# A change to a kernel

A Trainium2 kernel in Tile. Each change is traced through the code before it is run; then its result is given, and at the end why.

## The inputs

From the reference program:

~~~python
D_MODEL = 1024
BATCH = 1
SEQ = 512
DEPTH = 1
D_MIX = D_MODEL
ATT_WIDTH = D_MIX // 2
SSM_WIDTH = D_MIX - ATT_WIDTH
ATT_HEAD_DIM = 64
ATT_V_DIM = 2 * ATT_HEAD_DIM
ATT_HEADS = ATT_WIDTH // ATT_V_DIM
Q_BLOCK = 128
SSM_GROUP = 16
SSM_GROUPS = SSM_WIDTH // SSM_GROUP
SSM_STATE = 64
DT_MIN = 1e-3
DT_MAX = 1e-1
D_FF = 2816
D_IN = 3 * ATT_WIDTH + SSM_WIDTH
EPS = 1e-6
kernel_name = "hybrid_diffattn_s5_macaron_layer"
~~~

The reference program's inputs, by name, type and shape:

~~~text
x: float32 [1, 512, 1024]
ff1_pre_g: float32 [1, 1024]
ff1_w_gate: float32 [1, 1024, 2816]
ff1_w_up: float32 [1, 1024, 2816]
ff1_w_down: float32 [1, 2816, 1024]
ff1_post_g: float32 [1, 1024]
mix_pre_g: float32 [1, 1024]
w_in: float32 [1, 1024, 2048]
lambda_q1: float32 [1, 64]
lambda_k1: float32 [1, 64]
lambda_q2: float32 [1, 64]
lambda_k2: float32 [1, 64]
attn_subln_g: float32 [1, 128]
ssm_a_re: float32 [1, 32, 64]
ssm_a_im: float32 [1, 32, 64]
ssm_log_dt: float32 [1, 32]
ssm_b_re: float32 [1, 32, 64, 16]
ssm_b_im: float32 [1, 32, 64, 16]
ssm_c_re: float32 [1, 32, 16, 64]
ssm_c_im: float32 [1, 32, 16, 64]
ssm_d: float32 [1, 512]
ssm_w_glu: float32 [1, 512, 512]
ssm_b_glu: float32 [1, 512]
ssm_norm_g: float32 [1, 512]
w_out: float32 [1, 1024, 1024]
mix_post_g: float32 [1, 1024]
ff2_pre_g: float32 [1, 1024]
ff2_w_gate: float32 [1, 1024, 2816]
ff2_w_up: float32 [1, 1024, 2816]
ff2_w_down: float32 [1, 2816, 1024]
ff2_post_g: float32 [1, 1024]
~~~

## The kernel

This version passes the check below.

~~~python
from contextlib import ExitStack
import concourse.bass as bass
import concourse.tile as tile
from concourse import mybir
from concourse.masks import make_causal_mask, make_identity
from concourse._compat import with_exitstack
F32 = mybir.dt.float32
F32R = mybir.dt.float32r
BF16 = mybir.dt.bfloat16
I32 = mybir.dt.int32
AF = mybir.ActivationFunctionType
ALU = mybir.AluOpType
AX = mybir.AxisListType
P = 128
SEQ, DM, FF = 512, 1024, 2816
NT = SEQ // P
KD = DM // P
NF = FF // P
HEADS, HD, VD = 4, 64, 128
GROUPS, STATE, CH = 32, 64, 16
SW = GROUPS * CH
GP = GROUPS // 2
TC = 8
NC = SEQ // TC
EPS = 1e-6
LAM_INIT = 0.2
MASK = -1e30
STEPS = 3
PSLOTS = 8
@with_exitstack
def hybrid_layer(
    ctx: ExitStack,
    tc: tile.TileContext,
    x, ff1_pre_g, ff1_w_gate, ff1_w_up, ff1_w_down, ff1_post_g,
    mix_pre_g, w_in, lambda_q1, lambda_k1, lambda_q2, lambda_k2, attn_subln_g,
    ssm_a_re, ssm_a_im, ssm_log_dt, ssm_b_re, ssm_b_im, ssm_c_re, ssm_c_im,
    ssm_d, ssm_w_glu, ssm_b_glu, ssm_norm_g, w_out, mix_post_g,
    ff2_pre_g, ff2_w_gate, ff2_w_up, ff2_w_down, ff2_post_g,
    out,
):
    nc = tc.nc
    act, dve, pool, pe, sp = nc.scalar, nc.vector, nc.gpsimd, nc.tensor, nc.sync
    const = ctx.enter_context(tc.tile_pool(name="const", bufs=1))
    ring = ctx.enter_context(tc.tile_pool(name="ring", bufs=4))
    heap = ctx.enter_context(tc.tile_pool(name="heap", bufs=15))
    gains = ctx.enter_context(tc.tile_pool(name="gains", bufs=2))
    tmp = ctx.enter_context(tc.tile_pool(name="tmp", bufs=6))
    small = ctx.enter_context(tc.tile_pool(name="small", bufs=1))
    psum = ctx.enter_context(tc.tile_pool(name="psum", bufs=4, space=bass.MemoryType.PSUM))
    dram = ctx.enter_context(tc.tile_pool(name="dram", bufs=1, space=bass.MemoryType.DRAM))
    def page(shape, dtype=F32, name="page"):
        return heap.tile(shape, dtype, tag="page", name=name)
    def scratch(shape, dtype=F32, name="scratch"):
        return tmp.tile(shape, dtype, tag="scratch", name=name)
    def tiny(n, name="tiny", bufs=None, dtype=F32):
        return small.tile([P, n], dtype, tag=f"{name}{n}", name=name, bufs=bufs)
    def bank(tag="m", name="bank"):
        return psum.tile([P, 512], F32, tag=tag, name=name)
    ident = const.tile([P, P], F32, name="ident")
    make_identity(nc, ident)
    identb = const.tile([P, P], BF16, name="identb")
    pool.tensor_copy(identb, ident)
    cmask = const.tile([P, P], BF16, name="cmask")
    make_causal_mask(nc, cmask, MASK)
    mhalf = const.tile([P, 1], F32, name="mhalf")
    pool.memset(mhalf, -0.5)
    x_sb = [const.tile([P, DM], F32, name=f"x{t}") for t in range(NT)]
    for t in range(NT):
        act.dma_start(out=x_sb[t], in_=x[0, t * P:(t + 1) * P, :])
    def gain_row(g, n, name):
        tl = gains.tile([P, n], F32, tag="gain", name=name)
        pool.dma_start(out=tl, in_=g[0:1, 0:n].broadcast_to([P, n]))
        return tl
    def split(raw, wh, wl):
        act.copy(wh, raw)
        dve.tensor_tensor(wl, raw, wh.bitcast(F32), ALU.subtract)
    def weights(src, shape):
        raw = ring.tile(shape, F32, tag="raw", name="raw", bufs=3)
        sp.dma_start(out=raw, in_=src)
        wh = ring.tile(shape, F32R, tag="wh", name="wh")
        wl = ring.tile(shape, F32R, tag="wl", name="wl")
        split(raw, wh, wl)
        return wh, wl
    def mm3(ps, a, b, start, stop):
        pe.matmul(ps, a[0], b[0], start=start, stop=False)
        pe.matmul(ps, a[0], b[1], start=False, stop=False)
        pe.matmul(ps, a[1], b[0], start=False, stop=stop)
    def rsqrt_of(parts, eps):
        r = tiny(1, "rinv", bufs=8)
        if len(parts) == 2:
            s = tiny(1, "ssum", bufs=8)
            pool.tensor_tensor(s, parts[0], parts[1], ALU.add)
        else:
            s = parts[0]
        pool.tensor_scalar(r, s, eps, None, ALU.add)
        pool.tensor_tensor(r, r, mhalf, ALU.pow)
        return r
    def sum_sq(src, scale):
        junk = scratch(list(src.shape), BF16, "junk")
        s = tiny(1, "ss", bufs=12)
        act.activation(junk, src, AF.Square, scale=scale, accum_out=s)
        return s
    class Normed:
        def __init__(self, gain):
            self.g = gain_row(gain, DM, "pre_g")
            self.hi = [page([P, 4, SEQ], F32R, "xn_hi") for _ in range(2)]
            self.lo = [page([P, 4, SEQ], F32R, "xn_lo") for _ in range(2)]
        def tile(self, t):
            xt = x_sb[t]
            ss = [sum_sq(xt[:, h * 512:(h + 1) * 512], 1.0 / 32) for h in range(2)]
            r = rsqrt_of(ss, EPS)
            for h in range(2):
                xs = scratch([P, 512], F32, "xs")
                cs = slice(h * 512, (h + 1) * 512)
                dve.scalar_tensor_tensor(xs, xt[:, cs], r, self.g[:, cs], ALU.mult, ALU.mult)
                ps = bank(name="ps_xn")
                for k in range(4):
                    pe.transpose(ps[:, k * P:(k + 1) * P], xs[:, k * P:(k + 1) * P], ident)
                pv = ps.rearrange("p (k t) -> p k t", k=4)
                hi = self.hi[h][:, :, t * P:(t + 1) * P]
                act.copy(hi, pv)
                dve.tensor_tensor(self.lo[h][:, :, t * P:(t + 1) * P], pv, hi.bitcast(F32), ALU.subtract)
        def get(self, k, a=0, b=SEQ):
            return self.hi[k // 4][:, k % 4, a:b], self.lo[k // 4][:, k % 4, a:b]
    def col_weights(w, c0):
        return weights(w[0, :, c0:c0 + P].rearrange("(k p) c -> p k c", p=P), [P, KD, P])
    def col_mm(ps, w, xn, a, b):
        for k in range(KD):
            mm3(ps[:, a:b], (w[0][:, k, :], w[1][:, k, :]), xn.get(k, a, b), k == 0, k == KD - 1)
    def row_products(lhs, w, nf, c0, last, done, hooks={}):
        acc = [bank("acc", "acc") for _ in range(NT)]
        units = {}
        def rhs(f):
            if f // 2 not in units:
                src = w[0, (f // 2) * 256:(f // 2) * 256 + 256, c0:c0 + 512]
                units[f // 2] = weights(src.rearrange("(f p) c -> p f c", p=P), [P, 2, 512])
            u = units[f // 2]
            return u[0][:, f % 2, :], u[1][:, f % 2, :]
        def step(f, t):
            hi, lo = lhs(f)
            ts = slice(t * P, (t + 1) * P)
            mm3(acc[t], (hi[:, ts], lo[:, ts]), rhs(f), f == 0, f == nf - 1)
        for f in range(nf - last):
            for t in range(NT):
                step(f, t)
            if f in hooks:
                hooks[f]()
        for t in range(NT):
            for f in range(nf - last, nf):
                step(f, t)
            done(t, acc[t])
    def out_block(lhs, w, nf, last, gain, half, finished, hooks={}):
        g = gain_row(gain, DM, "post_g")
        keep = page([P, NT, 512], F32, "half0")
        ss0 = {}
        sc, eps = (1.0 / 16, 4 * EPS) if half else (1.0 / 32, EPS)
        def done0(t, ps):
            ss0[t] = sum_sq(ps, sc)
            dve.tensor_tensor(keep[:, t, :], ps, g[:, 0:512], ALU.mult)
        def done1(t, ps):
            ss1 = sum_sq(ps, sc)
            r = rsqrt_of([ss0[t], ss1], eps)
            h1 = scratch([P, 512], F32, "h1")
            dve.tensor_tensor(h1, ps, g[:, 512:1024], ALU.mult)
            dve.scalar_tensor_tensor(x_sb[t][:, 0:512], keep[:, t, :], r, x_sb[t][:, 0:512], ALU.mult, ALU.add)
            dve.scalar_tensor_tensor(x_sb[t][:, 512:1024], h1, r, x_sb[t][:, 512:1024], ALU.mult, ALU.add)
            finished(t)
        row_products(lhs, w, nf, 0, last, done0)
        row_products(lhs, w, nf, 512, last, done1, hooks)
    def gate_up(xn, w_gate, w_up, tick=None):
        h = {}
        def finish(f, ps_g, ps_u):
            if f % 2 == 0:
                h[f // 2] = page([P, 2, 2, SEQ], F32R, "h")
            sg = scratch([P, SEQ], F32, "sg")
            act.activation(sg, ps_g, AF.Silu)
            hf = scratch([P, SEQ], F32, "hf")
            dve.tensor_tensor(hf, sg, ps_u, ALU.mult)
            hi, lo = h[f // 2][:, f % 2, 0, :], h[f // 2][:, f % 2, 1, :]
            act.copy(hi, hf)
            dve.tensor_tensor(lo, hf, hi.bitcast(F32), ALU.subtract)
        lead = 2
        first = []
        for f in range(lead):
            for w in (w_gate, w_up):
                first.append((bank("acc", "ps_gu"), col_weights(w, f * P)))
        for a, b in ((0, 256), (256, 512)):
            for ps, wu in first:
                col_mm(ps, wu, xn, a, b)
        for f in range(lead):
            finish(f, first[2 * f][0], first[2 * f + 1][0])
        for f in range(lead, NF):
            pair = []
            for w in (w_gate, w_up):
                ps = bank("acc", "ps_gu")
                col_mm(ps, col_weights(w, f * P), xn, 0, SEQ)
                pair.append(ps)
                if tick:
                    tick()
            finish(f, *pair)
        return lambda f: (h[f // 2][:, f % 2, 0, :], h[f // 2][:, f % 2, 1, :])
    def horner(z, coefs, n, name):
        acc = tiny(n, name)
        dve.tensor_scalar(acc, z, coefs[0], coefs[1], ALU.mult, ALU.add)
        for c in coefs[2:]:
            dve.tensor_tensor(acc, acc, z, ALU.mult)
            dve.tensor_scalar(acc, acc, c, None, ALU.add)
        return acc
    MAGIC = 12582912.0
    def round_to_int(z, scale, n):
        k = tiny(n, "rk")
        dve.tensor_scalar(k, z, scale, None, ALU.mult)
        dve.tensor_scalar(k, k, MAGIC, None, ALU.add)
        dve.tensor_scalar(k, k, MAGIC, None, ALU.subtract)
        return k
    def reduced(z, k, parts, n):
        r = tiny(n, "rr")
        src = z
        for c in parts:
            dve.scalar_tensor_tensor(r, k, -c, src, ALU.mult, ALU.add)
            src = r
        return r
    def exp_rows(o, z, n):
        y = tiny(n, "ey")
        dve.tensor_scalar(y, z, 175.0, -174.0, ALU.min, ALU.max)
        dve.tensor_scalar(y, y, 0.5, None, ALU.mult)
        k = round_to_int(y, 1.4426950408889634, n)
        r = reduced(y, k, (0.693359375, -2.12194440e-4), n)
        p = horner(r, (1.9875691500e-4, 1.3981999507e-3, 8.3334519073e-3, 4.1665795894e-2,
                       1.6666665459e-1, 5.0000001201e-1), n, "ep")
        dve.tensor_tensor(p, p, r, ALU.mult)
        dve.tensor_tensor(p, p, r, ALU.mult)
        dve.tensor_tensor(p, p, r, ALU.add)
        dve.tensor_scalar(p, p, 1.0, None, ALU.add)
        ki = tiny(n, "eki", dtype=I32)
        dve.tensor_scalar(k, k, 127.0, None, ALU.add)
        dve.tensor_copy(ki, k)
        dve.tensor_single_scalar(ki, ki, 23, ALU.logical_shift_left)
        dve.tensor_tensor(p, p, ki.bitcast(F32), ALU.mult)
        dve.tensor_tensor(o, p, p, ALU.mult)
    def sincos_rows(s_out, c_out, z, n):
        k = round_to_int(z, 0.6366197723675814, n)
        r = reduced(z, k, (1.5703125, 4.837512969970703125e-4, 7.5497899548918821e-8), n)
        z2 = tiny(n, "z2")
        dve.tensor_tensor(z2, r, r, ALU.mult)
        s = horner(z2, (-1.9515295891e-4, 8.3321608736e-3, -1.6666654611e-1), n, "sp")
        dve.tensor_tensor(s, s, z2, ALU.mult)
        dve.tensor_tensor(s, s, r, ALU.mult)
        dve.tensor_tensor(s, s, r, ALU.add)
        c = horner(z2, (2.443315711809948e-5, -1.388731625493765e-3, 4.166664568298827e-2), n, "cp")
        dve.tensor_tensor(c, c, z2, ALU.mult)
        dve.tensor_scalar(c, c, -0.5, None, ALU.add)
        dve.tensor_tensor(c, c, z2, ALU.mult)
        dve.tensor_scalar(c, c, 1.0, None, ALU.add)
        ki = tiny(n, "ski", bufs=2, dtype=I32)
        dve.tensor_copy(ki, k)
        kn = tiny(n, "ski", bufs=2, dtype=I32)
        dve.tensor_single_scalar(kn, ki, 1, ALU.add)
        def bits(src, b, scale, add):
            m = tiny(n, "skm", bufs=1, dtype=I32)
            dve.tensor_single_scalar(m, src, b, ALU.bitwise_and)
            f = tiny(n, "skf", bufs=4)
            dve.tensor_copy(f, m)
            dve.tensor_scalar(f, f, scale, add, ALU.mult, ALU.add)
            return f
        odd = bits(ki, 1, 1.0, 0.0)
        even = bits(ki, 1, -1.0, 1.0)
        ssign = bits(ki, 2, -1.0, 1.0)
        csign = bits(kn, 2, -1.0, 1.0)
        for dst, a, b, sg in ((s_out, s, c, ssign), (c_out, c, s, csign)):
            t1 = tiny(n, "st", bufs=2)
            t2 = tiny(n, "st", bufs=2)
            dve.tensor_tensor(t1, a, even, ALU.mult)
            dve.tensor_tensor(t2, b, odd, ALU.mult)
            dve.tensor_tensor(t1, t1, t2, ALU.add)
            dve.tensor_tensor(dst, t1, sg, ALU.mult)
    def cmul_rows(o, a, b):
        t = tiny(2 * GP, "cm_t").rearrange("p (r g) -> p r g", r=2)
        u = tiny(2 * GP, "cm_u").rearrange("p (r g) -> p r g", r=2)
        dve.tensor_tensor(t, a, b[:, 0:1, :].broadcast_to([P, 2, GP]), ALU.mult)
        dve.tensor_tensor(u, a, b[:, 1:2, :].broadcast_to([P, 2, GP]), ALU.mult)
        dve.tensor_tensor(o[:, 0, :], t[:, 0, :], u[:, 1, :], ALU.subtract)
        dve.tensor_tensor(o[:, 1, :], t[:, 1, :], u[:, 0, :], ALU.add)
    def cmul_wide(o_re, o_im, a_re, a_im, f, g0, ng, inner):
        fr = f[:, 0, g0:g0 + ng].unsqueeze(2).broadcast_to([P, ng, inner])
        fi = f[:, 1, g0:g0 + ng].unsqueeze(2).broadcast_to([P, ng, inner])
        t = [pslot([P, ng, inner], F32, "cw") for _ in range(2)]
        dve.tensor_tensor(t[0], a_re, fr, ALU.mult)
        pool.tensor_tensor(t[1], a_im, fi, ALU.mult)
        dve.tensor_tensor(o_re, t[0], t[1], ALU.subtract)
        t = [pslot([P, ng, inner], F32, "cw") for _ in range(2)]
        dve.tensor_tensor(t[0], a_re, fi, ALU.mult)
        pool.tensor_tensor(t[1], a_im, fr, ALU.mult)
        dve.tensor_tensor(o_im, t[0], t[1], ALU.add)
    class Ssm:
        pass
    S = Ssm()
    slots = []
    def pslot(shape, dtype=F32, name=""):
        if not slots:
            for _ in range(PSLOTS // 4):
                pg = page([P, 4, 512], F32, "pslots")
                slots.extend(pg[:, j, :] for j in range(4))
        sl = slots[len(slots) and pslot.n % len(slots)]
        pslot.n += 1
        n = 1
        for d in shape[1:]:
            n *= d
        sl = sl[0:shape[0], 0:n]
        if len(shape) == 3:
            sl = sl.rearrange("p (a b) -> p a b", a=shape[1])
        if len(shape) == 4:
            sl = sl.rearrange("p (a b c) -> p a b c", a=shape[1], b=shape[2])
        return sl
    pslot.n = 0
    def ssm_small():
        rows = pslot([GP, 3, P], F32, "ssm_rows")
        sp.dma_start(out=rows[:, 0, :], in_=ssm_a_re[0].rearrange("(g two) p -> g (two p)", two=2))
        sp.dma_start(out=rows[:, 1, :], in_=ssm_a_im[0].rearrange("(g two) p -> g (two p)", two=2))
        ldt = const.tile([GP, 2], F32, name="ldt")
        sp.dma_start(out=ldt, in_=ssm_log_dt[0].rearrange("(g two) -> g two", two=2))
        dve.tensor_copy(rows[:, 2, :].rearrange("g (two p) -> g two p", two=2),
                        ldt.unsqueeze(2).broadcast_to([GP, 2, STATE]))
        lamv = pslot([P, 4, HD], F32, "lamv")
        for i, v in enumerate((lambda_q1, lambda_k1, lambda_q2, lambda_k2)):
            pool.dma_start(out=lamv[:, i, :], in_=v[0:1, :].broadcast_to([P, HD]))
        ps = bank(name="ps_par")
        for i in range(3):
            pe.transpose(ps[:, i * GP:(i + 1) * GP], rows[:, i, :], ident[0:GP, 0:GP])
        yield
        lam = const.tile([P, 2, GP], F32, name="lam")
        dve.tensor_copy(lam, ps[:, 0:2 * GP].rearrange("p (r g) -> p r g", r=2))
        args = const.tile([P, GP + 2], F32, name="exp_args")
        dve.tensor_copy(args[:, 0:GP], ps[:, 2 * GP:3 * GP])
        lp = pslot([P, 2, HD], F32, "lamp")
        dve.tensor_tensor(lp, lamv[:, 0:4:2, :], lamv[:, 1:4:2, :], ALU.mult)
        dve.tensor_reduce(args[:, GP:GP + 2], lp, AX.X, ALU.add)
        ex = const.tile([P, GP + 2], F32, name="exp_vals")
        yield
        exp_rows(ex, args, GP + 2)
        yield
        dt = ex[:, 0:GP]
        S.coef = const.tile([P, 2], F32, name="coef")
        pool.memset(S.coef[:, 0:1], 1.0)
        dve.tensor_tensor(S.coef[:, 1:2], ex[:, GP + 1:GP + 2], ex[:, GP:GP + 1], ALU.subtract)
        dve.tensor_scalar(S.coef[:, 1:2], S.coef[:, 1:2], -LAM_INIT, None, ALU.add)
        zr, zi = tiny(GP, "zr"), tiny(GP, "zi")
        dve.tensor_tensor(zr, lam[:, 0, :], dt, ALU.mult)
        dve.tensor_tensor(zi, lam[:, 1, :], dt, ALU.mult)
        mag = const.tile([P, GP], F32, name="mag")
        exp_rows(mag, zr, GP)
        yield
        ph = [const.tile([P, 2, GP], F32, name=f"phase{i}") for i in range(10)]
        sincos_rows(ph[0][:, 1, :], ph[0][:, 0, :], zi, GP)
        yield
        a = [const.tile([P, 2, GP], F32, name=f"a{i}") for i in range(3)]
        dve.tensor_tensor(a[0], ph[0], mag.unsqueeze(1).broadcast_to([P, 2, GP]), ALU.mult)
        for i in range(2):
            cmul_rows(a[i + 1], a[i], a[i])
        for i in range(9):
            cmul_rows(ph[i + 1], ph[i], ph[i])
        yield
        r8 = const.tile([P, GP], F32, name="r8")
        dve.tensor_tensor(r8, mag, mag, ALU.mult)
        dve.tensor_tensor(r8, r8, r8, ALU.mult)
        dve.tensor_tensor(r8, r8, r8, ALU.mult)
        den = tiny(GP, "den")
        d2 = tiny(GP, "d2")
        dve.tensor_tensor(den, lam[:, 0, :], lam[:, 0, :], ALU.mult)
        dve.tensor_tensor(d2, lam[:, 1, :], lam[:, 1, :], ALU.mult)
        dve.tensor_tensor(den, den, d2, ALU.add)
        dve.reciprocal(den, den)
        num = const.tile([P, 2, GP], F32, name="num")
        dve.tensor_copy(num, a[0])
        dve.tensor_scalar(num[:, 0, :], num[:, 0, :], -1.0, None, ALU.add)
        cl = const.tile([P, 2, GP], F32, name="conj_lam")
        dve.tensor_tensor(cl, lam, den.unsqueeze(1).broadcast_to([P, 2, GP]), ALU.mult)
        dve.tensor_scalar(cl[:, 1, :], cl[:, 1, :], -1.0, None, ALU.mult)
        fac = const.tile([P, 2, GP], F32, name="bfac")
        cmul_rows(fac, num, cl)
        yield
        S.a, S.ph, S.r8, S.fac = a, ph, r8, fac
        drow = pslot([GROUPS, CH], F32, "drow")
        sp.dma_start(out=drow, in_=ssm_d[0].rearrange("(g h) -> g h", h=CH))
        psd = bank(name="ps_d")
        pe.transpose(psd[0:CH, 0:GROUPS], drow, ident[0:GROUPS, 0:GROUPS])
        dcol = const.tile([CH, GROUPS], F32, name="dcol")
        dve.tensor_copy(dcol, psd[0:CH, 0:GROUPS])
        S.dcol = dcol
    def ssm_tables():
        cs = page([P, 2, GP, NC], F32, "phases")
        pool.memset(cs[:, 0, :, 0:1], 1.0)
        pool.memset(cs[:, 1, :, 0:1], 0.0)
        n = 1
        i = 3
        while n < NC:
            for g0 in range(0, GP, 8):
                gs = slice(g0, g0 + 8)
                cmul_wide(cs[:, 0, gs, n:2 * n], cs[:, 1, gs, n:2 * n],
                          cs[:, 0, gs, 0:n], cs[:, 1, gs, 0:n], S.ph[i], g0, 8, n)
                yield
            n *= 2
            i += 1
        S.cs_d = dram.tile([P, 2 * GP * NC], F32, name="cs_d")
        S.im_d = dram.tile([P, 4, 1024], F32, name="im_d")
        S.om_d = dram.tile([P, 4, 1024], F32, name="om_d")
        sp.dma_start(out=S.cs_d, in_=cs.rearrange("p r g c -> p (r g c)"))
        bt = pslot([P, 2, GP, CH], F32, "bt")
        sp.dma_start(out=bt[:, 0], in_=ssm_b_re[0].rearrange("(g two) p h -> (two p) g h", two=2))
        sp.dma_start(out=bt[:, 1], in_=ssm_b_im[0].rearrange("(g two) p h -> (two p) g h", two=2))
        prep = page([P, 4, 512], F32, "prep")
        bb = prep[:, 0, :].rearrange("p (r g h) -> p r g h", r=2, g=GP)
        c0 = prep[:, 1, :].rearrange("p (r g h) -> p r g h", r=2, g=GP)
        b2 = prep[:, 2, :].rearrange("p (g h) -> p g h", h=CH)
        c2 = prep[:, 3, :].rearrange("p (g h) -> p g h", h=CH)
        cmul_wide(bb[:, 0], bb[:, 1], bt[:, 0], bt[:, 1], S.fac, 0, GP, CH)
        yield
        for ri, c in enumerate((ssm_c_re, ssm_c_im)):
            ct = pslot([P, 4, 2, STATE], F32, "ct")
            for dup in range(2):
                sp.dma_start(out=ct[:, :, dup, :], in_=c[0].rearrange("(q g) h p -> (g h) q p", q=4))
            psc = bank(name="ps_c")
            for q in range(4):
                pe.transpose(psc[:, q * P:(q + 1) * P], ct[:, q].rearrange("p d s -> p (d s)"), ident)
            pv = psc.rearrange("p (g two h) -> p two g h", two=2, h=CH)
            for two in range(2):
                rows = slice(two * 64, two * 64 + 64)
                dve.tensor_copy(c0[rows, ri], pv[rows, two])
            yield
        for two in range(2):
            rows = slice(two * 64, two * 64 + 64)
            dve.tensor_copy(b2[0:64, two::2, :], bb[rows, 0])
            dve.tensor_copy(b2[64:128, two::2, :], bb[rows, 1])
            dve.tensor_copy(c2[0:64, two::2, :], c0[rows, 0])
            dve.tensor_scalar(c2[64:128, two::2, :], c0[rows, 1], -1.0, None, ALU.mult)
        S.prep = (bb, b2, c0, c2)
        S.kd = kd = dram.tile([CH, GROUPS, 112 + P], F32, name="kd")
        zt = pslot([CH, 112], F32, "zt")
        pool.memset(zt, 0.0)
        for q in range(4):
            sp.dma_start(out=kd[:, q * 8:q * 8 + 8, 0:112], in_=zt.unsqueeze(1).broadcast_to([CH, 8, 112]))
    def ssm_maps(blk):
        if True:
            bb, b2, c0, c2 = S.prep
            kd = S.kd
            g0 = blk * 4
            itca = page([P, 2, 2, 4, TC, CH], F32, "itca")
            it = itca[:, 0]
            dve.tensor_copy(it[:, :, :, 7, :], bb[:, :, g0:g0 + 4, :])
            m, i = 1, 0
            while m < TC:
                iv = it.rearrange("p r g t h -> p r g (t h)")
                src = slice((TC - m) * CH, TC * CH)
                dst = slice((TC - 2 * m) * CH, (TC - m) * CH)
                cmul_wide(iv[:, 0, :, dst], iv[:, 1, :, dst], iv[:, 0, :, src], iv[:, 1, :, src],
                          S.a[i], g0, 4, m * CH)
                yield
                m *= 2
                i += 1
            imom = page([P, 2, 1024], F32, "imom")
            imv = imom[:, 0, :].rearrange("p (r g s) -> p r g s", r=2, g=4)
            for ri in range(2):
                ps = bank(name="ps_it")
                for g in range(4):
                    pe.transpose(ps[:, g * P:(g + 1) * P], it[:, ri, g].rearrange("p t h -> p (t h)"), ident)
                act.copy(imv[:, ri], ps.rearrange("p (g s) -> p g s", g=4))
                yield
            ca = itca[:, 1]
            cv = ca.rearrange("p r g t h -> p r g (t h)")
            cmul_wide(ca[:, 0, :, 0, :], ca[:, 1, :, 0, :], c0[:, 0, g0:g0 + 4, :], c0[:, 1, g0:g0 + 4, :],
                      S.a[0], g0, 4, CH)
            yield
            m, i = 1, 0
            while m < TC:
                src = slice(0, m * CH)
                dst = slice(m * CH, 2 * m * CH)
                cmul_wide(cv[:, 0, :, dst], cv[:, 1, :, dst], cv[:, 0, :, src], cv[:, 1, :, src],
                          S.a[i], g0, 4, m * CH)
                yield
                m *= 2
                i += 1
            om = imom[:, 1, :].rearrange("p (g s) -> p g s", g=8)
            for two in range(2):
                rows = slice(two * 64, two * 64 + 64)
                dve.tensor_copy(om[0:64, two::2, :], cv[rows, 0])
                dve.tensor_scalar(om[64:128, two::2, :], cv[rows, 1], -1.0, None, ALU.mult)
            yield
            for q in range(2):
                ksb = pslot([CH, 4, P], F32, "ksb")
                gs = slice(blk * 8 + q * 4, blk * 8 + q * 4 + 4)
                ps = bank(name="ps_k")
                for g in range(4):
                    gg = blk * 8 + q * 4 + g
                    pe.matmul(ps[0:CH, g * P:g * P + CH], b2[:, gg, :], c2[:, gg, :],
                              start=(g == 0), stop=False, skip_group_check=True)
                    pe.matmul(ps[0:CH, g * P + CH:(g + 1) * P], b2[:, gg, :], om[:, q * 4 + g, 0:112],
                              start=False, stop=(g == 3), skip_group_check=True)
                act.copy(ksb, ps[0:CH].rearrange("p (g s) -> p g s", g=4))
                dd = pslot([CH, 4, CH], F32, "dd")
                pool.tensor_tensor(dd, S.dcol[:, gs].unsqueeze(2).broadcast_to([CH, 4, CH]),
                                   ident[0:CH, 0:CH].unsqueeze(1).broadcast_to([CH, 4, CH]), ALU.mult)
                pool.tensor_tensor(ksb[:, :, 0:CH], ksb[:, :, 0:CH], dd, ALU.add)
                sp.dma_start(out=kd[:, gs, 112:112 + P], in_=ksb)
                yield
            sp.dma_start(out=S.im_d[:, blk, :], in_=imom[:, 0, :])
            sp.dma_start(out=S.om_d[:, blk, :], in_=imom[:, 1, :])
    def ssm_parameters():
        yield from ssm_small()
        yield from ssm_tables()
        for blk in range(4):
            yield from ssm_maps(blk)
    def ssm_load_states():
        S.cs = page([P, 2, GP, NC], F32, "phases")
        sp.dma_start(out=S.cs.rearrange("p r g c -> p (r g c)"), in_=S.cs_d)
        S.im = []
        for j in range(2):
            t = page([P, 2, 1024], F32, "im")
            sp.dma_start(out=t, in_=S.im_d[:, 2 * j:2 * j + 2, :])
            S.im += [t[:, 0], t[:, 1]]
    def ssm_load_outputs():
        S.mm, S.om = [], []
        for j in range(2):
            t = page([P, 2, 1024], F32, "om")
            sp.dma_start(out=t, in_=S.om_d[:, 2 * j:2 * j + 2, :])
            S.om += [t[:, 0], t[:, 1]]
            t = page([P, 2, 1024], F32, "mm")
            tv = t.rearrange("p b (g s) -> p (b g) s", s=P)
            for tau in range(TC):
                sp.dma_start(out=tv[tau * CH:(tau + 1) * CH],
                             in_=S.kd[:, j * 16:j * 16 + 16, 112 - 16 * tau:240 - 16 * tau])
            S.mm += [t[:, 0], t[:, 1]]
    ud = dram.tile([SW, SEQ], F32, name="ud")
    def ssm_project(xn):
        units = [(bank("acc", "ps_u"), col_weights(w_in, 1536 + j * P)) for j in range(4)]
        for a, b in ((0, 256), (256, 512)):
            for ps, wu in units:
                col_mm(ps, wu, xn, a, b)
        for j, (ps, _) in enumerate(units):
            ut = scratch([P, TC, NC], F32, "ut")
            act.copy(ut, ps.rearrange("p (c t) -> p t c", t=TC))
            act.dma_start(out=ud[j * P:(j + 1) * P, :], in_=ut.rearrange("p t c -> p (t c)"))
        S.u = page([P, GROUPS, NC], F32, "u")
        for hf in range(2):
            src = ud[hf * 256:(hf + 1) * 256, :].rearrange("(g h) (t c) -> t h g c", h=CH, t=TC)
            for tau in range(TC):
                sp.dma_start(out=S.u[tau * CH:(tau + 1) * CH, hf * 16:hf * 16 + 16, :], in_=src[tau])
        S.g = page([P, 4, SW], F32, "g")
        S.x = {}
    def ssm_states(blk):
        imv = S.im[blk].rearrange("p (r g s) -> p r g s", r=2, g=4)
        ps = bank(name="ps_s")
        pv = ps.rearrange("p (r gc) -> p r gc", r=2)
        for g in range(4):
            for two in range(2):
                for ri in range(2):
                    pe.matmul(pv[two * 64:two * 64 + 64, ri, g * NC:(g + 1) * NC],
                              imv[:, ri, g, two * 64:two * 64 + 64], S.u[:, blk * 8 + g * 2 + two, :],
                              start=True, stop=True, skip_group_check=True)
        gs = slice(blk * 4, blk * 4 + 4)
        cos = S.cs[:, 0, gs, :].rearrange("p g c -> p (g c)").unsqueeze(1).broadcast_to([P, 2, 256])
        sin = S.cs[:, 1, gs, :].rearrange("p g c -> p (g c)").unsqueeze(1).broadcast_to([P, 2, 256])
        tcos = scratch([P, 2, 256], F32, "tcos")
        tsin = scratch([P, 2, 256], F32, "tsin")
        dve.tensor_tensor(tcos, pv, cos, ALU.mult)
        dve.tensor_tensor(tsin, pv, sin, ALU.mult)
        z = scratch([P, 2, 256], F32, "z")
        pool.tensor_tensor(z[:, 0], tcos[:, 0], tsin[:, 1], ALU.add)
        pool.tensor_tensor(z[:, 1], tcos[:, 1], tsin[:, 0], ALU.subtract)
        w = scratch([P, 2, 256], F32, "w")
        for ri in range(2):
            for g in range(4):
                cs = slice(g * NC, (g + 1) * NC)
                dve.tensor_tensor_scan(w[:, ri, cs], S.r8[:, blk * 4 + g:blk * 4 + g + 1].broadcast_to([P, NC]),
                                       z[:, ri, cs], 0.0, ALU.mult, ALU.add)
        wcos = scratch([P, 2, 256], F32, "wcos")
        wsin = scratch([P, 2, 256], F32, "wsin")
        dve.tensor_tensor(wcos, w, cos, ALU.mult)
        pool.tensor_tensor(wsin, w, sin, ALU.mult)
        xt = scratch([P, 8, NC], F32, "xt")
        pool.memset(xt[:, :, 0:1], 0.0)
        v = lambda tl, ri, rows: tl[rows, ri, :].rearrange("p (g c) -> p g c", g=4)[:, :, 0:NC - 1]
        for two in range(2):
            rows = slice(two * 64, two * 64 + 64)
            dve.tensor_tensor(xt[0:64, two::2, 1:NC], v(wcos, 0, rows), v(wsin, 1, rows), ALU.subtract)
            dve.tensor_tensor(xt[64:128, two::2, 1:NC], v(wcos, 1, rows), v(wsin, 0, rows), ALU.add)
        S.x[blk] = xt
    def ssm_outputs(blk):
        mm = S.mm[blk].rearrange("p (g i par h) -> p g par i h", g=8, i=4, par=2)
        om = S.om[blk].rearrange("p (g i par h) -> p g par i h", g=8, i=4, par=2)
        ps = bank(name="ps_y")
        for par in range(2):
            for g in range(8):
                o = ps[par * 64:par * 64 + 64, g * 64:(g + 1) * 64]
                pe.matmul(o, S.u[:, blk * 8 + g, :], mm[:, g, par], start=(g == 0), stop=False, skip_group_check=True)
                pe.matmul(o, S.x[blk][:, g, :], om[:, g, par], start=False, stop=(g == 7), skip_group_check=True)
        act.activation(S.g[:, :, blk * P:(blk + 1) * P].rearrange("p i (g h) -> p i g h", h=CH),
                       ps.rearrange("p (g i h) -> p i g h", g=8, i=4), AF.Gelu_apprx_tanh)
    def glu_init():
        S.wg = [weights(ssm_w_glu[0, j * 256:(j + 1) * 256, :].rearrange("(k p) c -> p k c", p=P), [P, 2, SW])
                for j in range(2)]
        S.bias = gain_row(ssm_b_glu, SW, "b_glu")
        S.ng = gain_row(ssm_norm_g, SW, "norm_g")
        S.o = [page([P, 4, SEQ], F32R, "o_ssm") for _ in range(2)]
    def glu(i):
        gi = S.g[:, i, :]
        ps = bank(name="ps_gt")
        for k in range(4):
            pe.transpose(ps[:, k * P:(k + 1) * P], gi[:, k * P:(k + 1) * P], ident)
        gh = scratch([P, 512], F32R, "gh")
        gl = scratch([P, 512], F32R, "gl")
        split(ps, gh, gl)
        pz = bank(name="ps_z")
        for k in range(4):
            ks = slice(k * P, (k + 1) * P)
            mm3(pz, (gh[:, ks], gl[:, ks]), (S.wg[k // 2][0][:, k % 2, :], S.wg[k // 2][1][:, k % 2, :]),
                k == 0, k == 3)
        zt = scratch([P, 512], F32, "zt2")
        dve.tensor_tensor(zt, pz, S.bias, ALU.add)
        th = scratch([P, 512], F32, "th")
        act.activation(th, zt, AF.Tanh, scale=0.5)
        og = scratch([P, 512], F32, "og")
        dve.scalar_tensor_tensor(og, th, 1.0, gi, ALU.add, ALU.mult)
        ss = sum_sq(og, 0.5 / (512.0 ** 0.5))
        r = rsqrt_of([ss], EPS)
        rh = tiny(1, "rh", bufs=4)
        pool.tensor_scalar(rh, r, 0.5, None, ALU.mult)
        dve.scalar_tensor_tensor(og, og, rh, S.ng, ALU.mult, ALU.mult)
        po = bank(name="ps_os")
        for k in range(4):
            pe.transpose(po[:, k * P:(k + 1) * P], og[:, k * P:(k + 1) * P], ident)
        pv = po.rearrange("p (k par c) -> p k par c", k=4, par=2)
        for par in range(2):
            hi = S.o[0][:, :, 2 * i + par::TC]
            act.copy(hi, pv[:, :, par, :])
            dve.tensor_tensor(S.o[1][:, :, 2 * i + par::TC], pv[:, :, par, :], hi.bitcast(F32), ALU.subtract)
    A = Ssm()
    def att_values(xn):
        A.v = page([P, NT, HEADS * VD], F32, "v")
        row_products(xn.get, w_in, KD, 1024, 2, lambda t, ps: act.copy(A.v[:, t, :], ps))
        A.sub = const.tile([P, VD], F32, name="subln")
        pool.dma_start(out=A.sub, in_=attn_subln_g[0:1, :].broadcast_to([P, VD]))
        dve.tensor_scalar(A.sub, A.sub, 1.0 - LAM_INIT, None, ALU.mult)
        A.o = []
    def att_project(h, xn):
        qk = page([P, 3, SEQ], F32, "qk")
        ps = bank("acc", "ps_q")
        col_mm(ps, col_weights(w_in, h * P), xn, 0, SEQ)
        pool.memset(qk[64:128, 0, :], 0.0)
        pool.memset(qk[0:64, 1, :], 0.0)
        act.mul(qk[0:64, 0, :], ps[0:64], HD ** -0.5)
        act.mul(qk[64:128, 1, :], ps[64:128], HD ** -0.5)
        ps = bank("acc", "ps_k2")
        col_mm(ps, col_weights(w_in, 512 + h * P), xn, 0, SEQ)
        act.copy(qk[:, 2, :], ps)
        return qk
    def attend(h, qk):
        if h % 2 == 0:
            A.o.append(page([P, 2, 2, SEQ], F32R, "o_att"))
        po = bank("acc", "ps_o")
        for i in range(NT):
            n = (i + 1) * P
            pr, ssum = [], tiny(2, "psum", bufs=4)
            for c in range(2):
                ps = bank(name="ps_sc")
                pe.matmul(ps[:, 0:n], qk[:, c, i * P:(i + 1) * P], qk[:, 2, 0:n], start=True, stop=False)
                pe.matmul(ps[:, i * P:n], identb, cmask, start=False, stop=True)
                mx = tiny(1, "mx", bufs=8)
                dve.tensor_reduce(mx, ps[:, 0:n], AX.X, ALU.max, negate=True)
                p = scratch([P, SEQ], F32, "p")
                act.activation(p[:, 0:n], ps[:, 0:n], AF.Exp, bias=mx, accum_out=ssum[:, c:c + 1])
                pr.append(p)
            rc = tiny(2, "rc", bufs=4)
            dve.reciprocal(rc, ssum)
            dve.tensor_tensor(rc, rc, S.coef, ALU.mult)
            dve.tensor_scalar(pr[0][:, 0:n], pr[0][:, 0:n], rc[:, 0:1], None, ALU.mult)
            dve.scalar_tensor_tensor(pr[0][:, 0:n], pr[1][:, 0:n], rc[:, 1:2], pr[0][:, 0:n], ALU.mult, ALU.add)
            pt = bank(name="ps_at")
            for kb in range(i + 1):
                pe.transpose(pt[:, kb * P:(kb + 1) * P], pr[0][:, kb * P:(kb + 1) * P], ident)
            at = scratch([P, SEQ], F32, "at")
            act.copy(at[:, 0:n], pt[:, 0:n])
            os = slice(i * VD, (i + 1) * VD)
            for kb in range(i + 1):
                pe.matmul(po[:, os], at[:, kb * P:(kb + 1) * P], A.v[:, kb, h * VD:(h + 1) * VD],
                          start=(kb == 0), stop=(kb == i), skip_group_check=True)
            ss = sum_sq(po[:, os], 1.0 / (VD ** 0.5))
            r = rsqrt_of([ss], EPS)
            on = scratch([P, VD], F32, "on")
            dve.scalar_tensor_tensor(on, po[:, os], r, A.sub, ALU.mult, ALU.mult)
            pq = bank(name="ps_ot")
            pe.transpose(pq[:, 0:P], on, ident)
            hi = A.o[h // 2][:, h % 2, 0, i * P:(i + 1) * P]
            act.copy(hi, pq[:, 0:P])
            dve.tensor_tensor(A.o[h // 2][:, h % 2, 1, i * P:(i + 1) * P], pq[:, 0:P], hi.bitcast(F32), ALU.subtract)
    xn = Normed(ff1_pre_g)
    for t in range(NT):
        xn.tile(t)
    background = ssm_parameters()
    def tick():
        for _ in range(STEPS):
            next(background, None)
    lhs = gate_up(xn, ff1_w_gate, ff1_w_up, tick)
    for _ in background:
        pass
    def next_norm(gain):
        box = {}
        def fin(t):
            if "n" not in box:
                box["n"] = Normed(gain)
            box["n"].tile(t)
        return box, fin
    box, fin = next_norm(mix_pre_g)
    out_block(lhs, ff1_w_down, NF, 6, ff1_post_g, True, fin, {1: ssm_load_states, 13: ssm_load_outputs})
    xn = box["n"]
    ssm_project(xn)
    for b in range(4):
        ssm_states(b)
    att_values(xn)
    for b in range(4):
        ssm_outputs(b)
    qk = {0: att_project(0, xn)}
    glu_init()
    for i in range(4):
        glu(i)
    qk[1] = att_project(1, xn)
    attend(0, qk[0])
    qk[2] = att_project(2, xn)
    attend(1, qk[1])
    qk[3] = att_project(3, xn)
    attend(2, qk[2])
    attend(3, qk[3])
    def mixed(f):
        if f < 4:
            return S.o[0][:, f, :], S.o[1][:, f, :]
        f -= 4
        return A.o[f // 2][:, f % 2, 0, :], A.o[f // 2][:, f % 2, 1, :]
    class WOut:
        def __getitem__(self, idx):
            b, rows, cols = idx
            r0 = (rows.start + 512) % 1024
            return w_out[b, r0:r0 + 256, cols]
    box, fin = next_norm(ff2_pre_g)
    out_block(mixed, WOut(), 8, 4, mix_post_g, False, fin)
    xn = box["n"]
    lhs = gate_up(xn, ff2_w_gate, ff2_w_up)
    def store(t):
        act.dma_start(out=out[0, t * P:(t + 1) * P, :], in_=x_sb[t])
    out_block(lhs, ff2_w_down, NF, 6, ff2_post_g, True, store)
_INS = [
    "x", "ff1_pre_g", "ff1_w_gate", "ff1_w_up", "ff1_w_down", "ff1_post_g",
    "mix_pre_g", "w_in", "lambda_q1", "lambda_k1", "lambda_q2", "lambda_k2", "attn_subln_g",
    "ssm_a_re", "ssm_a_im", "ssm_log_dt", "ssm_b_re", "ssm_b_im", "ssm_c_re", "ssm_c_im",
    "ssm_d", "ssm_w_glu", "ssm_b_glu", "ssm_norm_g", "w_out", "mix_post_g",
    "ff2_pre_g", "ff2_w_gate", "ff2_w_up", "ff2_w_down", "ff2_post_g",
]
_OUTS = [((1, 512, 1024), "float32")]
def kernel(**inputs):
    import numpy as _np
    import concourse.bacc as _bacc
    import concourse.tile as _tile
    from concourse import mybir as _mybir
    from concourse.bass_utils import run_bass_kernel_spmd as _run
    nc = _bacc.Bacc("TRN2", target_bir_lowering=False, num_devices=1)
    arrays, args = {}, []
    for name in _INS:
        a = _np.ascontiguousarray(inputs[name])
        arrays[f"in_{name}_dram"] = a
        args.append(nc.dram_tensor(f"in_{name}_dram", a.shape, _mybir.dt.from_np(a.dtype), kind="ExternalInput").ap())
    for i, (shape, dtype) in enumerate(_OUTS):
        dt = _mybir.dt.from_np(_np.dtype(dtype))
        args.append(nc.dram_tensor(f"out_{i}_dram", shape, dt, kind="ExternalOutput").ap())
    with _tile.TileContext(nc) as tc:
        hybrid_layer(tc, *args)
    r = _run(nc, [arrays], core_ids=[0])
    got = tuple(r.results[0][f"out_{i}_dram"] for i in range(len(_OUTS)))
    return got[0]
~~~

## The check

Each version is built for the chip and then run in the instruction-level simulator with its race detector on. The run must end, and the outputs must be finite and agree with the reference within bounds. A version can fail by a data race, a semaphore race, a deadlock, NaN or inf, wrong values, a read of memory that it has not written, or a refusal by the build. The simulator fills memory that was never written with NaN and refuses most reads of bytes that still belong to an earlier tile. Tile gives a tile its slot at its first write; tiles of one tag take their slots in the order in which the code first writes them, while other ready work may be reordered; a deadlock over slots is found when the kernel is built. The race detector takes semaphore waits and drains, with what follows from them, as order. Queue order serves between TensorE's matmuls and transposes, except in the row-tile case below; on another engine it does not order a compute instruction's write after an earlier compute instruction's read, whatever the distance. It also counts as data races, when nothing orders them, two engines on one PSUM bank and 32-partition quadrant, reads included; two matmuls from different row tiles of one tiling mode into one bank and quadrant; and two Pool instructions in which different Q7 cores both read or both write the same 16 partitions, the cores being counted from each operand's start partition. A wait on an engine's compute instruction covers its earlier compute instructions. Most reads of SBUF or PSUM bytes last written under another tensor's name are refused, padding included.

## Change 1, to the kernel above

~~~diff
--- before.py
+++ after.py
@@ -25,7 +25,7 @@
 EPS = 1e-6
 LAM_INIT = 0.2
 MASK = -1e30
-STEPS = 3
+SHARE = 2
 PSLOTS = 8
 @with_exitstack
 def hybrid_layer(
@@ -327,7 +327,7 @@
         ps = bank(name="ps_par")
         for i in range(3):
             pe.transpose(ps[:, i * GP:(i + 1) * GP], rows[:, i, :], ident[0:GP, 0:GP])
-        yield
+        yield 0.8
         lam = const.tile([P, 2, GP], F32, name="lam")
         dve.tensor_copy(lam, ps[:, 0:2 * GP].rearrange("p (r g) -> p r g", r=2))
         args = const.tile([P, GP + 2], F32, name="exp_args")
@@ -336,9 +336,9 @@
         dve.tensor_tensor(lp, lamv[:, 0:4:2, :], lamv[:, 1:4:2, :], ALU.mult)
         dve.tensor_reduce(args[:, GP:GP + 2], lp, AX.X, ALU.add)
         ex = const.tile([P, GP + 2], F32, name="exp_vals")
-        yield
+        yield 0.8
         exp_rows(ex, args, GP + 2)
-        yield
+        yield 2.5
         dt = ex[:, 0:GP]
         S.coef = const.tile([P, 2], F32, name="coef")
         pool.memset(S.coef[:, 0:1], 1.0)
@@ -349,17 +349,17 @@
         dve.tensor_tensor(zi, lam[:, 1, :], dt, ALU.mult)
         mag = const.tile([P, GP], F32, name="mag")
         exp_rows(mag, zr, GP)
-        yield
+        yield 2.5
         ph = [const.tile([P, 2, GP], F32, name=f"phase{i}") for i in range(10)]
         sincos_rows(ph[0][:, 1, :], ph[0][:, 0, :], zi, GP)
-        yield
+        yield 4.5
         a = [const.tile([P, 2, GP], F32, name=f"a{i}") for i in range(3)]
         dve.tensor_tensor(a[0], ph[0], mag.unsqueeze(1).broadcast_to([P, 2, GP]), ALU.mult)
         for i in range(2):
             cmul_rows(a[i + 1], a[i], a[i])
         for i in range(9):
             cmul_rows(ph[i + 1], ph[i], ph[i])
-        yield
+            yield 0.4
         r8 = const.tile([P, GP], F32, name="r8")
         dve.tensor_tensor(r8, mag, mag, ALU.mult)
         dve.tensor_tensor(r8, r8, r8, ALU.mult)
@@ -378,7 +378,7 @@
         dve.tensor_scalar(cl[:, 1, :], cl[:, 1, :], -1.0, None, ALU.mult)
         fac = const.tile([P, 2, GP], F32, name="bfac")
         cmul_rows(fac, num, cl)
-        yield
+        yield 0.8
         S.a, S.ph, S.r8, S.fac = a, ph, r8, fac
         drow = pslot([GROUPS, CH], F32, "drow")
         sp.dma_start(out=drow, in_=ssm_d[0].rearrange("(g h) -> g h", h=CH))
@@ -398,7 +398,7 @@
                 gs = slice(g0, g0 + 8)
                 cmul_wide(cs[:, 0, gs, n:2 * n], cs[:, 1, gs, n:2 * n],
                           cs[:, 0, gs, 0:n], cs[:, 1, gs, 0:n], S.ph[i], g0, 8, n)
-                yield
+                yield 0.4 + 0.0043 * 8 * n
             n *= 2
             i += 1
         S.cs_d = dram.tile([P, 2 * GP * NC], F32, name="cs_d")
@@ -414,7 +414,7 @@
         b2 = prep[:, 2, :].rearrange("p (g h) -> p g h", h=CH)
         c2 = prep[:, 3, :].rearrange("p (g h) -> p g h", h=CH)
         cmul_wide(bb[:, 0], bb[:, 1], bt[:, 0], bt[:, 1], S.fac, 0, GP, CH)
-        yield
+        yield 0.8
         for ri, c in enumerate((ssm_c_re, ssm_c_im)):
             ct = pslot([P, 4, 2, STATE], F32, "ct")
             for dup in range(2):
@@ -426,7 +426,7 @@
             for two in range(2):
                 rows = slice(two * 64, two * 64 + 64)
                 dve.tensor_copy(c0[rows, ri], pv[rows, two])
-            yield
+            yield 0.8
         for two in range(2):
             rows = slice(two * 64, two * 64 + 64)
             dve.tensor_copy(b2[0:64, two::2, :], bb[rows, 0])
@@ -454,7 +454,7 @@
                 dst = slice((TC - 2 * m) * CH, (TC - m) * CH)
                 cmul_wide(iv[:, 0, :, dst], iv[:, 1, :, dst], iv[:, 0, :, src], iv[:, 1, :, src],
                           S.a[i], g0, 4, m * CH)
-                yield
+                yield 0.4 + 0.0043 * 4 * m * CH
                 m *= 2
                 i += 1
             imom = page([P, 2, 1024], F32, "imom")
@@ -464,19 +464,19 @@
                 for g in range(4):
                     pe.transpose(ps[:, g * P:(g + 1) * P], it[:, ri, g].rearrange("p t h -> p (t h)"), ident)
                 act.copy(imv[:, ri], ps.rearrange("p (g s) -> p g s", g=4))
-                yield
+                yield 0.8
             ca = itca[:, 1]
             cv = ca.rearrange("p r g t h -> p r g (t h)")
             cmul_wide(ca[:, 0, :, 0, :], ca[:, 1, :, 0, :], c0[:, 0, g0:g0 + 4, :], c0[:, 1, g0:g0 + 4, :],
                       S.a[0], g0, 4, CH)
-            yield
+            yield 0.8
             m, i = 1, 0
             while m < TC:
                 src = slice(0, m * CH)
                 dst = slice(m * CH, 2 * m * CH)
                 cmul_wide(cv[:, 0, :, dst], cv[:, 1, :, dst], cv[:, 0, :, src], cv[:, 1, :, src],
                           S.a[i], g0, 4, m * CH)
-                yield
+                yield 0.4 + 0.0043 * 4 * m * CH
                 m *= 2
                 i += 1
             om = imom[:, 1, :].rearrange("p (g s) -> p g s", g=8)
@@ -484,7 +484,7 @@
                 rows = slice(two * 64, two * 64 + 64)
                 dve.tensor_copy(om[0:64, two::2, :], cv[rows, 0])
                 dve.tensor_scalar(om[64:128, two::2, :], cv[rows, 1], -1.0, None, ALU.mult)
-            yield
+            yield 0.8
             for q in range(2):
                 ksb = pslot([CH, 4, P], F32, "ksb")
                 gs = slice(blk * 8 + q * 4, blk * 8 + q * 4 + 4)
@@ -501,7 +501,7 @@
                                    ident[0:CH, 0:CH].unsqueeze(1).broadcast_to([CH, 4, CH]), ALU.mult)
                 pool.tensor_tensor(ksb[:, :, 0:CH], ksb[:, :, 0:CH], dd, ALU.add)
                 sp.dma_start(out=kd[:, gs, 112:112 + P], in_=ksb)
-                yield
+                yield 0.8
             sp.dma_start(out=S.im_d[:, blk, :], in_=imom[:, 0, :])
             sp.dma_start(out=S.om_d[:, blk, :], in_=imom[:, 1, :])
     def ssm_parameters():
@@ -696,9 +696,14 @@
     for t in range(NT):
         xn.tile(t)
     background = ssm_parameters()
+    credit = [0.0]
     def tick():
-        for _ in range(STEPS):
-            next(background, None)
+        credit[0] += SHARE
+        while credit[0] > 0:
+            cost = next(background, None)
+            if cost is None:
+                break
+            credit[0] -= cost
     lhs = gate_up(xn, ff1_w_gate, ff1_w_up, tick)
     for _ in background:
         pass
~~~

### Trace

1. Hunks in order.
   - `STEPS = 3` becomes `SHARE = 2`. No buffer is touched.
   - In `ssm_small` each bare `yield` gets a number: 0.8, 0.8, 2.5, 2.5, 4.5, then 0.8 at the end. The yield after the nine-trip `ph` loop moves inside it as `yield 0.4`. This touches tags `cm_t`, `cm_u` and the const tiles.
   - In `ssm_tables` the yields become `0.4 + 0.0043 * 8 * n`, 0.8, and 0.8 twice. This touches the pages `phases`, `pslots` and `prep`.
   - In `ssm_maps` the yields become `0.4 + 0.0043 * 4 * m * CH` in both doubling loops and 0.8 elsewhere. This touches the pages `itca` and `imom` and the PSUM tag `m`.
   - `tick` now adds 2 to `credit[0]` and advances the generator while the credit is positive. This alters where background instructions stand among the `gate_up` instructions, and so the first-write order of tag `page` (15 slots).

2. The yield inside the `ph` loop: does anything read `ph` or `a` before it is written? The loop still runs to the end before `r8` and before `S.a, S.ph, S.r8, S.fac = a, ph, r8, fac`. `for _ in background: pass` drains whatever remains, and numeric yields pass through `yield from`. No value or operand changes.

3. Could the `while` spin or stop early? Every cost is positive, so the credit falls on each advance. `next(background, None)` gives `None` only at exhaustion, and the test is `cost is None`. The loop ends properly.

4. The remaining matter is pace. Background costs:
   - small: 0.8+0.8+2.5+2.5+4.5+9·0.4+0.8 = 15.5.
   - tables: 12·0.4 + 2·0.0344·63 = 9.13, plus 0.8 and 1.6, giving 11.53. The sum so far is 27.03.
   - one block of `ssm_maps`: each doubling loop has m = 1, 2, 4 with 0.675, 0.950, 1.501 = 3.13, so two loops are 6.25. Six yields of 0.8 add 4.8. The block is 11.05.
   - Blocks 0 to 3 therefore end at 38.09, 49.14, 60.19 and 71.25.

   `gate_up` calls `tick` twice for each f from 2, so before `finish(f, ...)` there have been 2(f−1) ticks, with credit 4(f−1). The background ends in tick 36, at f = 19.

5. The old pace, for comparison: 7 + 15 + 4·12 = 70 yields at 3 per tick. Block 3 starts after 58 yields, in tick 20 (f = 11), and its `imom` is first written in that tick or the next. `h[6]` is first written in `finish(12)`, after 66 yields. So all background pages were asked for before `h[6]`. A wait by `h[6]` then ended when block 3 finished, which needed no further page.

6. Who holds the 15 `page` slots? `Normed` holds 4 (`xn_hi`, `xn_lo`) until the last `col_mm` at f = 21. `pslots` holds 2 and `prep` 1, both used through block 3 (`pslot` in `cmul_wide`; `b2`, `c2`, `c0`). `phases` is released after the `S.cs_d` DMA. Each block takes `itca` and `imom`. Each even f adds one `h` page, and all `h` pages live until the down projection. Fixed use is 7, leaving 8.

7. First new trips at the new pace.
   - f = 12, credit 44: block 1 (38.09 to 49.14) is under way, and its `imom` (at 41.2) is already written. Held: 7 + `h[0..5]` 6 + 2 = 15. `h[6]` waits for `itca` of block 1. The rest of block 1 needs no new page, so this wait ends.
   - Tick 25 (f = 14, credit 50): the generator passes 49.14 and writes `itca` of block 2, which takes the slot freed by `imom` of block 1. Held: 7 + `h[0..6]` 7 + 1 = 15.
   - Tick 26 (credit 52): the three yields of the first doubling loop reach 49.82, 50.77 and 52.27, and the loop stops there. `imom` of block 2 is not yet written.
   - `finish(14)`: `h[7]` is first written by `act.copy(hi, hf)`. All 15 slots are held.

8. Can any holder release before `h[7]`?
   - `itca` of block 2 is still read by `act.copy(imv[:, ri], ...)` through its transposes and by `dve.tensor_copy(om[0:64, two::2, :], cv[rows, 0])`. Those write `imom` of block 2, whose first write is later in the code (tick 27) under the same tag, so it stands behind `h[7]`.
   - `prep` and the `pslots` pages wait on blocks 2 and 3, which stand behind that same `imom`.
   - `h[0..6]` wait for `row_products`, which needs all `h`.

9. Could the `xn` pages be released by running matmuls ahead to f = 21? `finish` frees its banks by writing `sg` and `hf`, both in tag `scratch` with 6 slots. With `h[7]` blocked, `hf` of 14 to 18 stay held (5 slots) and `sg` of 19 takes the sixth. `hf` of 19 then has no slot, so `ps_u` of 19 keeps its `acc` bank. With f = 20 holding two banks, only the bank of `ps_g` 19 comes free. It serves `ps_g` of 21, and `ps_u` of 21 has none. The last reader of `xn` cannot run, so its 4 pages stay. The cycle is closed.

10. Does the finding rest on fine rounding? Block 3 starts its `itca` after 60.19, in tick 31 (f = 17), after `h[8]` at credit 60. By then the fixed 7 plus nine `h` pages is 16, already above 15. The shortage holds by a wide margin.

11. Remaining places: the `cm_t` and `cm_u` tiles are rewritten in code order as before, and the background's tag `m` banks are each drained without a new page except `ps_it`, which joins the same cycle. No new operand or dtype appears.

12. Weighing: values and operands are unchanged, while slower pacing places late background pages behind `h` pages that never free. The slot wait closes on itself on every schedule, and would be found when the kernel is built. The forecast is a deadlock over the `page` slots, first at `h[7]` against `imom` of block 2.

Verdict before the run: it deadlocks (chance of passing: 4 in 100).

### Result

The version deadlocked.

~~~text
DeadlockException: Deadlock detected!
Tile b_glu_4217 (needed by I-4218, InstDMACopy from kernel.py::72) is waiting for a slot of tag 'gain' of pool 'gains' (bufs=2); all of that tag's slots are held by post_g_2562, pre_g_3235.
Tile h_1918 (needed by I-1923, InstTensorCopy from kernel.py::180) is waiting for a slot of tag 'page' of pool 'heap' (bufs=15); all of that tag's slots are held by h_1109, h_1323, h_1507, h_1717, h_443, h_570, h_851, itca_1867, prep_1239, pslots_487, pslots_488, xn_hi_103, xn_hi_104, xn_lo_105, xn_lo_106.
Tile hf_2421 (needed by I-2422, InstTensorTensor from kernel.py::178) is waiting for a slot of tag 'scratch' of pool 'tmp' (bufs=6); all of that tag's slots are held by hf_1921, hf_2020, hf_2125, hf_2222, hf_2321, sg_2419.
Tile ps_gu_2525 (needed by I-2532, InstMatmult from kernel.py::85) is waiting for a slot of tag 'acc' of pool 'psum' (bufs=4); all of that tag's slots are held by ps_gu_2373, ps_gu_2425, ps_gu_2456, ps_gu_2494.
Tile wh_2661 (needed by I-2663, InstTensorCopy from kernel.py::75) is waiting for a slot of tag 'wh' (without tag= or offset=, a tile's tag is its name) of pool 'ring' (bufs=4); all of that tag's slots are held by wh_2528, wh_2571, wh_2601, wh_2631.
Tile raw_2749 (needed by I-2750, InstDMACopy from kernel.py::79) is waiting for a slot of tag 'raw' (without tag= or offset=, a tile's tag is its name) of pool 'ring' (bufs=3); all of that tag's slots are held by raw_2659, raw_2689, raw_2719.
If the tiles on a line above must be live at the same time, raise bufs= for their tag or give some of them another tag.
  line 777, in kernel: with _tile.TileContext(nc) as tc:
~~~

## Trying a fix

Steps 7 to 9 found this: `h_1918` is `h[7]`, its tag's 15 holders are the count given there with `itca_1867` of block 2, and the `hf`, `sg` and `ps_gu` lines are step 9's chain. `SHARE = 2` is too slow; it is enough that block 3's `imom` precedes `h[6]`.

~~~diff
--- before.py
+++ after.py
@@ -26,5 +26,5 @@
 LAM_INIT = 0.2
 MASK = -1e30
-SHARE = 2
+SHARE = 3
 PSLOTS = 8
 @with_exitstack
~~~

Block 3's `imom` is written once credit passes 63.32; tick 22, before `finish(12)`, brings 66. At `h[6]` the holders are 7 fixed pages, six `h` pages, `itca` and `imom`: 15. That wait ends with block 3, which asks for no further page. Afterwards 11 `h` and 4 `xn` pages fill 15 exactly, as in the passing kernel. The margin of that order is 2.68 credits; the remaining risk is an unforeseen interleaving in another tag, which is small. Chance of passing: 93 in 100.

The patched version passed the check.

The run confirms that the patched version builds and meets the bounds in the simulator; it was not run on a chip. `SHARE = 3` cures the fault: the cost-weighted ticks stay, and only the lighter share per tick is given up. The margin of 2.68 credits by which block 3's `imom` precedes `h[6]` rests on hand-set costs.

## Why change 1 failed

The deciding rule is the check's: tiles of one tag are first written in the order in which the code writes them. A page that the current holders need in order to finish therefore cannot pass a longer-lived page of the same tag that comes before it in the code.

In the first kernel, three yields per tick put block 3's `imom` ahead of `h[6]`, so no `h` page that had to wait stood before a background page.

On a chip. The build stops while the instructions are being ordered, so no program exists and nothing reaches a chip.

The trace in hindsight. The forecast was right, and steps 7 to 9 decided it.

Step 7, "Tick 26 (credit 52): the three yields": 49.82 and 50.77 fall in tick 25 (credit 50); only 52.27 falls in tick 26. The state at `finish(14)` is unchanged.

Step 10, "by a wide margin": 16 against 15 is one page over, and the end of block 2 at 60.19 lies only 0.19 credits past the credit of 60 at `h[8]`. The shortage itself holds.

The recounted costs (27.03, 11.05 per block, about 71.25) and the old pace of 70 yields hold. The first run settles the doubt of step 9, whether running ahead could free the `xn` pages at `SHARE = 2`: it did not.

To carry over. When background work is repaced against a foreground that shares a slot tag, list the first writes of that tag in the new code order. Check that no long-lived tile takes the last slot ahead of a page which the current holders need in order to finish.
